# A change to a kernel

A Trainium2 kernel in raw Bass. Each change is traced through the code before it is run; then its result is given, and at the end why.

## The inputs

From the reference program:

~~~python
D_MODEL = 1024
BATCH = 1
SEQ = 512
DEPTH = 1
MIX_WIDTH = D_MODEL
ATTN_WIDTH = MIX_WIDTH // 2
SSM_WIDTH = MIX_WIDTH - ATTN_WIDTH
HEAD_DIM = 64
N_HEADS = ATTN_WIDTH // HEAD_DIM
DILATED_BRANCHES = ((128, 1), (512, 4), (2048, 16))
BLOCK = 128
SSM_GROUP = 16
N_SSM_GROUPS = SSM_WIDTH // SSM_GROUP
STATE_DIM = 64
D_FF = 2816
IN_WIDTH = 3 * ATTN_WIDTH + SSM_WIDTH
NORM_EPS = 1e-6
DT_MIN = 1e-3
DT_MAX = 1e-1
DEPTH_2 = 2
D_MIX = D_MODEL
D_POOL = D_MIX // 2
D_HGRN = D_MIX - D_POOL
POOL_WINDOWS = (2, 4, 8, 16)
N_POOL_GROUPS = len(POOL_WINDOWS)
POOL_GROUP_DIM = D_POOL // N_POOL_GROUPS
HGRN_HEADS = 4
HGRN_HEAD_DIM = D_HGRN // HGRN_HEADS
CHUNK = 64
D_IN = D_POOL + 4 * D_HGRN
D_FF_2 = ((8 * D_MODEL // 3 + 127) // 128) * 128
ALPHA = (2.0 * DEPTH_2) ** 0.25
BETA = (8.0 * DEPTH_2) ** -0.25
LN_EPS = 1e-5
RMS_EPS = 1e-6
_drawn_inputs = setup_inputs
def setup_inputs(seed=0):
    out = dict(first_inputs(seed))
    for name, value in second_inputs(seed + 1).items():
        if name != "x":
            out[name + "_2"] = value
    return out
def setup_inputs(seed=0):
    import zlib
    import numpy as np
    out = dict(_drawn_inputs(seed))
    spreads = {}
    factors = {'a_re': 64.0,
     'b_glu': 8.0,
     'ffn2_post_g': 3.235,
     'pool_scale_2': 8.0,
     'hgrn_norm_g_2': 24.543,
     'b_re': 2.845,
     'b_im': 2.882,
     'c_re': 2.846,
     'c_im': 2.725}
    for name, (base, spread) in spreads.items():
        noise = np.random.default_rng([zlib.crc32(name.encode()), seed]).standard_normal(out[name].shape)
        drawn = base * np.exp(spread * noise) if base else spread * noise
        out[name] = __import__('jax').numpy.asarray(drawn.astype(out[name].dtype))
    for name, factor in factors.items():
        out[name] = (out[name] * factor).astype(out[name].dtype)
    return out
~~~

## The kernel

This version passes the check below. Parts that the changes do not touch are left out, as marked.

~~~python
import math
import concourse.bass as bass
from concourse import mybir
P = 128
T = 512
D = 1024
KD = D // P
NF = 2816 // P
F32 = mybir.dt.float32
F32R = mybir.dt.float32r
U8 = mybir.dt.uint8
ALU = mybir.AluOpType
ACT = mybir.ActivationFunctionType
AX_X = mybir.AxisListType.X
MUL, ADD, SUB = ALU.mult, ALU.add, ALU.subtract
ALPHA = 4.0 ** 0.25
NR = 3
NH = 3
# ... lines 19 to 30 left out
def stream_plan():
# ... lines 32 to 37 left out
    def ffn_in(gate, up, base):
        for j in range(0, NF, 2):
            groups((gate, gate, up, up), (j, j + 1, base + j, base + j + 1))
# ... lines 41 to 58 left out
class Queue:
    def __init__(self, sem):
        self.sem = sem
        self.ops = []
        self.n = 0
    def __call__(self, fn, *waits, sig=True):
        self.ops.append((waits, fn, sig))
# ... lines 66 to 68 left out
        return (self.sem, self.n)
def flat(waits):
    for w in waits:
        if w is None:
            continue
        if isinstance(w, list):
            yield from flat(w)
        else:
            yield w
def run_queue(eng, queue):
    seen = {}
    for waits, fn, sig in queue.ops:
        need = {}
        for sem, value in flat(waits):
            if value > max(seen.get(id(sem), 0), need.get(id(sem), (None, 0))[1]):
                need[id(sem)] = (sem, value)
        for key, (sem, value) in need.items():
            eng.wait_ge(sem, value)
            seen[key] = value
        ins = fn(eng)
        if sig is True:
# ... lines 90 to 96 stand in the diff
    ds = [nc.alloc_semaphore(f"ds{i}") for i in range(NR)]
    dx = [nc.alloc_semaphore(f"dx{i}") for i in range(4)]
    pe, act, dve, pool = (Queue(sem[n]) for n in ("pe", "act", "dve", "pool"))
    sp = Queue(None)
    top = [1152]
    def at(name, shape, dt, offset=None):
        size = math.prod(shape[1:]) * (1 if dt == U8 else 4)
        if offset is None:
# ... lines 105 to 107 left out
    X = at("X", [P, KD, T], F32)
    Hh = at("Hh", [P, KD, T], F32R)
    Hl = at("Hl", [P, KD, T], F32R)
# ... lines 111 to 114 left out
    msk = at("msk", [P, 8, P], U8)
    ones = at("ones", [P, P], F32)
    epsc = at("epsc", [P, 4], F32)
    gh = at("gh", [P, 16], F32)
    rcol = at("rcol", [P, 48], F32)
    hcol = at("hcol", [P, 32], F32)
    small = at("small", [P, 64], F32)
    acc = at("acc", [P, T], F32)
    zsum = at("zsum", [P, T], F32)
    Rb = at("Rb", [P, T], F32)
    MUb = at("MUb", [P, T], F32)
    tmp = [at(f"tmp{i}", [P, T], F32) for i in range(5)]
    dgt = at("dgt", [P, 4, P], F32)
    sq = at("sq", [P, T], F32)
# ... lines 129 to 133 left out
    arena = top[0]
# ... lines 135 to 142 left out
    Ah, _ = ar("Ah", [P, NF, T], F32R)
    Al, _ = ar("Al", [P, NF, T], F32R)
    Y, _ = ar("Y", [P, KD, T], F32)
    cur[0] = arena
    Qf, _ = ar("Qf", [P, 4, T], F32)
    Kf, _ = ar("Kf", [P, 4, T], F32)
    Vt, _ = ar("Vt", [P, 4, T], F32)
# ... lines 150 to 154 left out
    Gre, _ = ar("Gre", [P, 16, 9, 16], F32)
    Gim, _ = ar("Gim", [P, 16, 9, 16], F32)
    Wri, o_wr = ar("Wri", [P, 2, 16, 8, 16], F32)
    W3, _ = ar("W3", [P, 32, P], F32, o_u2)
    yh, _ = ar("yh", [P, 4, T], F32R, o_u2)
    yl, _ = ar("yl", [P, 4, T], F32R, o_u2 + 8192)
    yg, _ = ar("yg", [P, 4, T], F32, o_up)
    Kr, _ = ar("Kr", [P, 32, P], F32, o_w1)
    Y2, _ = ar("Y2", [P, 8, T], F32, o_w1)
    FS, _ = ar("FS", [P, 64, 2, 16], F32, o_wr)
    XS, _ = ar("XS", [P, 64, 2, 16], F32, o_wr + 8192)
    Wt, _ = ar("Wt", [P, 16, 8, 16], F32, o_pt)
    Gt, _ = ar("Gt", [P, 16, 9, 16], F32, o_wr)
    cur[0] = arena
    QP, _ = ar("QP", [P, 4, T], F32)
    KS, _ = ar("KS", [P, 4, T], F32)
    FT, _ = ar("FT", [P, 4, T], F32)
    TT, _ = ar("TT", [P, 4 * T], F32)
    V2, _ = ar("V2", [P, 4, T], F32)
    Sc, _ = ar("Sc", [P, 4, 4, T], F32)
    Sg, _ = ar("Sg", [P, 4, T], F32)
    Oh, _ = ar("Oh", [P, 4, T], F32)
    U3, _ = ar("U3", [P, 4, 16 + T], F32)
    PA, _ = ar("PA", [P, 2, 16 + T], F32)
    Dp, Cn = zsum, MUb
    bank_t = [nc.alloc_psum_tensor(f"bank{i}", [P, T], F32) for i in range(8)]
    bfree = [[] for _ in range(8)]
    bnext = [0]
    def bank():
        while bfree[bnext[0] % 8] is None:
            bnext[0] += 1
        i = bnext[0] % 8
        bnext[0] += 1
        w = bfree[i]
        bfree[i] = None
        return i, bank_t[i], w
    def c(name, i=None, n=1):
        a, b = COLS[name]
        return cst[:, a:b] if i is None else cst[:, a + i:a + i + n]
    ident = c("ident")
    def mm(out, lhsT, rhs, start, stop, *waits, sig=False, skip=False):
        return pe(lambda e: e.matmul(out, lhsT, rhs, start=start, stop=stop, skip_group_check=skip),
                  *waits, sig=sig)
    def tr(out, in_, idn, *waits, sig=False):
        return pe(lambda e: e.transpose(out, in_, idn), *waits, sig=sig)
    def A(out, in_, func, *waits, **kw):
        return act(lambda e: e.activation(out, in_, func, **kw), *waits)
    def tt(q, out, a, b, op, *waits):
        return q(lambda e: e.tensor_tensor(out, a, b, op), *waits)
    def ts(q, out, a, s1, s2, op0, op1, *waits):
        if op1 is None:
            return q(lambda e: e.tensor_scalar(out, a, s1, None, op0), *waits)
        return q(lambda e: e.tensor_scalar(out, a, s1, s2, op0, op1), *waits)
    def stt(out, a, s, b, op0, op1, *waits, **kw):
        return dve(lambda e: e.scalar_tensor_tensor(out, a, s, b, op0, op1, **kw), *waits)
    def f32(ap):
        return ap.bitcast(F32)
# ... lines 212 to 217 left out
    def prep(u):
        if u >= n_units:
            return
        r, h = u % NR, u % NH
        hi = A(whi[:, h, :], wraw[:, r, :], ACT.Copy, (ds[r], 16 * (u // NR + 1)), unit_used.get(u - NH))
        lo_done[u] = tt(dve, wlo[:, h, :], wraw[:, r, :], f32(whi[:, h, :]), SUB, hi)
        load(u + NR)
# ... lines 225 to 232 left out
    def mm3(out, sh, sl, mh, ml, start, stop, waits, unit, sig=False):
        mm(out, sh, mh, start, False, *waits)
# ... lines 235 to 239 left out
    def gemm_group(mh, ml, hw):
        banks = [bank() for _ in range(4)]
        for k in range(KD):
            for i in range(4):
                hi, lo, w, unit = wtile()
# ... lines 245 to 248 left out
    def gemm_tokens(toks, hw):
        banks = [bank() for _ in range(4)]
        for k in range(KD):
            hi, lo, w, unit = wtile(4)
            for m in range(4):
                out = banks[m][1][:, :]
                ww = [w, hw[k], banks[m][2] if k == 0 else None]
                mm(out, toks(Hh, k, m), hi, k == 0, False, *ww)
                mm(out, toks(Hl, k, m), hi, False, False)
                last = k == KD - 1
                t = mm(out, toks(Hh, k, m), lo, False, last, sig=m == 3 and (last or unit is not None))
            if unit is not None:
                unit_used[unit] = t
        return [b[0] for b in banks], t
    def gemm_row(nk, mh, ml, mw, mid=None):
        i, b, w0 = bank()
        for k in range(nk):
            hi, lo, w, unit = wtile()
            t = mm3(b[:, :], hi, lo, mh[:, k, :], ml[:, k, :], k == 0, k == nk - 1,
                    [w, mw[k], w0 if k == 0 else None], unit, sig=k == nk - 1)
            if mid is not None:
                mid(k)
        return i, t
    for k in range(0, KD, 2):
        sp(lambda e, k=k: e.dma_start(X[:, k:k + 2, :], x_d[:, k:k + 2, :]), sig=dx[k // 2])
        if k == 0:
            sp(lambda e: e.dma_start(cst[:, :], cst_d), sig=sem["s_cst"])
    for u in range(NR):
        load(u)
    sp(lambda e: e.dma_start(tmp[4][:, :], s5_d[:, 0, :]), sig=sem["s_s5"])
    sp(lambda e: e.dma_start(MUb[:, :], s5_d[:, 1, :]), sig=sem["s_s5"])
    sp(lambda e: e.dma_start(Y[:, 0:2, :], msk_d), sig=sem["s_msk"])
    cst_in = (sem["s_cst"], 16)
    ones_in = pool(lambda e: e.memset(ones[:, :], 1.0))
# ... lines 283 to 298 stand in the diff
            lo = tt(dve, Hl[:, k, :], src, f32(Hh[:, k, :]), SUB, hi, ready, state["h_used"])
        else:
# ... lines 301 to 370 stand in the diff
        for j in range(0, NF, 2):
# ... lines 372 to 484 stand in the diff
        a_re, a_im, ldt = c("a_re"), c("a_im"), c("log_dt")
        def S(i):
            return sp5[:, i, :]
        s5_in = (sem["s_s5"], 32)
        seq = [None]
        def v(fn):
            seq[0] = dve(fn, seq[0], cst_in)
            return seq[0]
        def vtt(o, a, b, op):
            return v(lambda e: e.tensor_tensor(o, a, b, op))
        def vts(o, a, s1, s2, op0, op1=None):
            if op1 is None:
                return v(lambda e: e.tensor_scalar(o, a, s1, None, op0))
            return v(lambda e: e.tensor_scalar(o, a, s1, s2, op0, op1))
        def vstt(o, a, s, b, op0, op1):
# ... lines 500 to 511 stand in the diff
        vstt(S(5), S(4), -c1, S(2), MUL, ADD)
# ... lines 513 to 521 stand in the diff
        def PW(i, m):
            return pw[:, i, m, :]
        v(lambda e: e.memset(PW(0, 0), 1.0))
        v(lambda e: e.memset(PW(1, 0), 0.0))
        vtt(PW(0, 1), S(3), S(9), MUL)
        vtt(PW(1, 1), S(3), S(8), MUL)
        for m in range(2, 9):
            vtt(S(10), PW(0, m - 1), PW(0, 1), MUL)
            vtt(S(11), PW(1, m - 1), PW(1, 1), MUL)
            vtt(PW(0, m), S(10), S(11), SUB)
# ... lines 532 to 537 stand in the diff
            vts(PW(4, m), PW(1, 7 - m), 1.0, None, MUL)
        vts(M8[:, 0, 0:16], PW(0, 8), 1.0, None, MUL)
# ... lines 540 to 545 stand in the diff
        vtt(S(11), S(11), S(12), ADD)
        v(lambda e: e.reciprocal(S(12), S(11)))
        vtt(S(13), S(10), a_re, MUL)
        vtt(S(14), PW(1, 1), a_im, MUL)
        vtt(S(13), S(13), S(14), ADD)
        vtt(S(13), S(13), S(12), MUL)
        vtt(S(14), PW(1, 1), a_re, MUL)
# ... lines 553 to 572 stand in the diff
            return pw[:, i, 0:n, :].rearrange("p m a -> p a m").unsqueeze(3).to_broadcast([P, 16, n, 16])
        def chans(ap, n):
            return ap.unsqueeze(2).to_broadcast([P, 16, n, 16])
        seq = [af]
        def p(o, a, b, op):
            for pr in range(0, 16, 4):
                last = pool(lambda e, pr=pr: e.tensor_tensor(o[:, pr:pr + 4], a[:, pr:pr + 4], b[:, pr:pr + 4], op),
                            *seq)
            seq[0] = last
# ... lines 582 to 587 left out
        p(wre, wre, Wt[:, :, :, :], SUB)
        p(wim, rr, bi, MUL)
        p(Wt[:, :, :, :], ri, br, MUL)
        w_in = p(wim, wim, Wt[:, :, :, :], ADD)
        return w_in
    def s5_big2(w1_read):
        def powers(i, n):
            return pw[:, i, 0:n, :].rearrange("p m a -> p a m").unsqueeze(3).to_broadcast([P, 16, n, 16])
        seq = [[w1_read, state["arena"]]]
        def p(o, a, b, op):
            for pr in range(0, 16, 4):
                last = pool(lambda e, pr=pr: e.tensor_tensor(o[:, pr:pr + 4], a[:, pr:pr + 4], b[:, pr:pr + 4], op),
                            *seq)
            seq[0] = last
            return last
        cr = MUb[:, 0:256].rearrange("p (a b) -> p a b", b=16).unsqueeze(2).to_broadcast([P, 16, 9, 16])
        ci = MUb[:, 256:512].rearrange("p (a b) -> p a b", b=16).unsqueeze(2).to_broadcast([P, 16, 9, 16])
        gr, gi, gt = Gre[:, :, :, :], Gim[:, :, :, :], Gt[:, :, :, :]
        p(gr, powers(0, 9), cr, MUL)
        p(gt, powers(1, 9), ci, MUL)
        p(gr, gr, gt, SUB)
# ... lines 609 to 619 stand in the diff
            e = A(U2[:, :, m, :], b[:, :].rearrange("p (g n) -> p g n", n=16), ACT.Copy, t, rc, state["arena"],
                  scale=rcol[:, 4 + m:5 + m])
            bfree[banks[m]] = [e]
            u2.append(e)
        banks, t = gemm_group(Hh, Hl, hw)
        qk = []
        for i in range(4):
            e = stt(Qf[:, i, :], bank_t[banks[i]][:, :], 0.125, Rb[:, :], MUL, MUL, t, rb, state["arena"])
            bfree[banks[i]] = [e]
            qk.append(e)
        ups = []
        for q in range(8):
            i, b, w0 = bank()
            for s in range(4):
                t = tr(b[0:64, s * P:(s + 1) * P], U2[:, 4 * q + s, :, :], ident, u2, w0, cst_in, sig=s == 3)
            src = b[0:64, :].rearrange("p (g j s) -> p g j s", g=4, s=2)
            e1 = A(Up[0:64, 4 * q:4 * q + 4, :], src[:, :, :, 0], ACT.Copy, t, state["arena"])
            e2 = A(Up[64:128, 4 * q:4 * q + 4, :], src[:, :, :, 1], ACT.Copy, t, state["arena"])
            bfree[i] = [e2]
            ups.append(e2)
        u2_read = t
        banks, t = gemm_group(Hh, Hl, hw)
        for i in range(4):
            e = tt(dve, Kf[:, i, :], bank_t[banks[i]][:, :], Rb[:, :], MUL, t, rb, state["arena"])
            bfree[banks[i]] = [e]
            qk.append(e)
        state["Rb_used"] = e
        w1 = []
        for q in range(8):
            i, b, w0 = bank()
            for s in range(4):
                t = tr(b[:, s * P:(s + 1) * P], Wri[:, s % 2, 2 * q + s // 2, :, :], ident, w_in, w0, cst_in,
                       sig=s == 3)
            for s in range(2):
                src = b[:, s * 256:(s + 1) * 256].rearrange("p (r g q) -> p g r q", r=2, g=2)
# ... lines 655 to 663 left out
        banks, t = gemm_tokens(lambda h, k, m: h[:, k, m * P:(m + 1) * P], hw)
# ... lines 665 to 674 left out
        for q in range(4):
# ... lines 676 to 682 left out
            for g2 in range(2):
                for ri in range(2):
                    dst = FS[64 * g2:64 * g2 + 64, :, ri, 4 * q:4 * q + 4].rearrange("p j a -> p a j")
                    src = v4[64 * ri:64 * ri + 64, :, g2, :]
# ... lines 687 to 712 left out
        for m in range(8):
            sp(lambda en, m=m: en.dma_start(W3[16 * m:16 * m + 16, :, 16 * m:P], Kr[0:16, :, 0:P - 16 * m]), e, w3z,
               sig=sem["s_w3"])
        w3_in = (sem["s_w3"], 16 * 8)
        sp(lambda en: en.dma_start(Dp[:, :], att_d[:, 0, :]), state["zsum_used"], sig=sem["s_att"])
        sp(lambda en: en.dma_start(Cn[:, :], att_d[:, 1, :]), g_in, sig=sem["s_att"])
        att_in = (sem["s_att"], 32)
# ... lines 720 to 723 left out
        for j in range(63):
            xj = XS[:, j, :, :].rearrange("p a b -> p (a b)").unsqueeze(1).to_broadcast([P, 2, 32])
            a = pool(lambda e, xj=xj: e.tensor_tensor(st, xj, M, MUL), xw, fs, s5_in, sx)
            b_ = pool(lambda e, j=j: e.tensor_tensor(XS[:, j + 1, :, :], st[:, :, 0:16], FS[:, j, :, :], ADD), a)
            xw = pool(lambda e, j=j: e.tensor_tensor(XS[:, j + 1, :, :], XS[:, j + 1, :, :], st[:, :, 16:32], ADD), b_)
        state["small_used"] = xw
        def s5_out():
            y2 = []
            for q in range(8):
# ... lines 733 to 742 left out
                src = b[0:64, :].rearrange("p (s t n) -> p s t n", s=4, t=8)
# ... lines 744 to 753 left out
            for cb in range(4):
# ... lines 755 to 761 left out
                hi = A(yh[:, cb, :], yg[:, cb, :], ACT.Copy, g, mats_read)
                lo = tt(dve, yl[:, cb, :], yg[:, cb, :], f32(yh[:, cb, :]), SUB, hi, mats_read)
                yw.append([hi, lo])
            return yw
        def head(h):
# ... lines 767 to 770 left out
            for tb in range(4):
# ... lines 772 to 776 left out
                s1 = stt(s[:, 0:n], Dp[:, T - n:T], -slope, b[:, 0:n], MUL, ADD, t, att_in, state["tmp"][tb % 2])
# ... lines 778 to 795 left out
            if h % 2 == 0:
                state["ob"] = bank()
            i, b, w0 = state["ob"]
            for sb in range(4):
                t = mm(b[r, sb * P:T], Vt[:, sb, 64 * h:64 * h + 64], PT[:, sb, sb * P:T], sb == 0, sb == 3, vt, ptw, w0,
# ... lines 801 to 804 left out
            hi = A(Hh[:, hb, :], b[:, :], ACT.Copy, t, state["h_used"])
            lo = tt(dve, Hl[:, hb, :], b[:, :], f32(Hh[:, hb, :]), SUB, hi, state["h_used"])
            bfree[i] = [hi, lo]
            return [hi, lo]
        mw = []
        for h in range(HEADS):
            m = head(h)
            if m:
                mw.append(m)
            if h == 5:
                yw = s5_out()
        for nb in range(4):
            i, t = gemm_row(4, yh, yl, yw)
            s = A(tmp[nb][:, :], bank_t[i][:, :], ACT.Sigmoid, t, state["tmp"][nb], cst_in, bias=c("b_glu", nb))
            bfree[i] = [s]
            m = tt(dve, tmp[nb][:, :], tmp[nb][:, :], yg[:, nb, :], MUL, s)
            hi = A(Hh[:, 4 + nb, :], tmp[nb][:, :], ACT.Copy, m, state["h_used"])
            lo = tt(dve, Hl[:, 4 + nb, :], tmp[nb][:, :], f32(Hh[:, 4 + nb, :]), SUB, hi, state["h_used"])
            state["tmp"][nb] = lo
            mw.append([hi, lo])
        state["zsum_used"] = state["MUb_used"] = lo
        state["arena"] = [t, lo]
# ... lines 827 to 836 stand in the diff
        banks, t = gemm_group(Hh, Hl, hw)
        ft, ks = [], []
        for h in range(4):
            b = bank_t[banks[h]]
            s = A(FT[:, h, :], b[:, :], ACT.Sigmoid, t, af)
            s2 = A(KS[:, h, :], b[:, :], ACT.Sigmoid, t, af, scale=-1.0)
            bfree[banks[h]] = [s2]
            ft.append(ts(dve, FT[:, h, :], FT[:, h, :], hcol[:, 8 + 4 * l + h:9 + 4 * l + h],
                         hcol[:, 4 * l + h:4 * l + h + 1], MUL, ADD, s, lb_in))
            ks.append(ts(dve, KS[:, h, :], KS[:, h, :], hcol[:, 8 + 4 * l + h:9 + 4 * l + h], None, MUL, None, s2, lb_in))
        banks, t = gemm_group(Hh, Hl, hw)
        qp = []
        for h in range(4):
            e = A(QP[:, h, :], bank_t[banks[h]][:, :], ACT.Copy, t, af, scale=P ** -0.5)
            bfree[banks[h]] = [e]
            qp.append(e)
# ... lines 853 to 855 left out
        cur = {"q": qp, "k": ks, "t": [ft], "T": fflat, "toff": 0, "used": None, "sw": []}
        def decays(n):
            if n == 0:
                return
            if n == 1:
                cur["q"] = [tt(dve, flat4, flat4, fflat, MUL, cur["q"], ft, cur["used"])]
                return
            m = n // 2
            nb = 4 * T // n
# ... lines 865 to 875 left out
        def level(li):
            decays(LEVELS[li])
            sw = []
            for h in range(4):
# ... lines 880 to 886 left out
                src = b[:, :].rearrange("p (i t) -> p i t", i=4)
# ... lines 888 to 914 left out
        banks, t = gemm_tokens(lambda h, k, m: h[:, k, m * P:(m + 1) * P], hw)
# ... lines 916 to 922 left out
        banks, t = gemm_group(Hh, Hl, hw)
# ... lines 924 to 930 left out
        banks, t = gemm_group(Hh, Hl, hw)
        h_used = t
# ... lines 933 to 938 left out
        mw = [None] * KD
        pw_ = []
        pa = None
        for g in range(4):
            w = 2 << g
            src, sw_ = U3[:, g, :], ug[g]
            d = 1
            n = 0
            while d < w:
                dst = PA[:, n % 2, :]
                sw_ = tt(pool, dst[:, 16:16 + T], src[:, 16:16 + T], src[:, 16 - d:16 - d + T], ADD, sw_, zp, pa)
                src = dst
# ... lines 951 to 954 left out
            e1 = stt(p_[:, :], last[:, 16:16 + T], 1.0 / w, U3[:, g, 16:16 + T], MUL, SUB, sw_, state["tmp"][g])
            e2 = tt(dve, tmp[4][:, 0:16], last[:, 16:32], c("rcount", 16 * g, 16), MUL, sw_, cst_in, state["tmp"][4])
            e3 = tt(dve, p_[:, 0:16], tmp[4][:, 0:16], U3[:, g, 16:32], SUB, e2, e1)
            pa = e2
            state["tmp"][4] = e3
            hi = A(Hh[:, g, :], p_[:, :], ACT.Copy, e3, h_used)
            lo = tt(dve, Hl[:, g, :], p_[:, :], f32(Hh[:, g, :]), SUB, hi, h_used)
            state["tmp"][g] = lo
            pw_.append([hi, lo])
        level(5)
        level(6)
        for g in range(4):
            i, b, w0 = bank()
            hi, lo, w, unit = wtile()
            t = mm3(b[:, :], hi, lo, Hh[:, g, :], Hl[:, g, :], True, True, [w, pw_[g], w0], unit, sig=True)
            sc = c("pool_scale", 4 * l + g)
            hi = A(Hh[:, g, :], b[:, :], ACT.Copy, t, scale=sc)
            lo = stt(Hl[:, g, :], b[:, :], sc, f32(Hh[:, g, :]), MUL, SUB, hi)
            bfree[i] = [hi, lo]
            mw[g] = [hi, lo]
# ... lines 975 to 977 left out
        oh = []
        i0, b0, wb = bank()
        for h in range(4):
            i, b, w0 = bank()
            for m in range(4):
                t = mm(b[:, m * P:T], V2[:, m, h * P:(h + 1) * P], Sc[:, h, m, m * P:T], m == 0, m == 3, vt, cur["sw"],
                       cur["far"], w0, sig=m == 3)
# ... lines 985 to 991 stand in the diff
              bias=epsc[:, 0:1])
        bfree[i0] = [s]
        r = dve(lambda e: e.reciprocal(rcol[:, 0:16], small[:, 0:16]), s, state.get("rcol_used"))
# ... lines 995 to 1002 stand in the diff
            hi = A(Hh[:, 4 + h, :], tmp[h][:, :], ACT.Copy, e, h_used)
            lo = tt(dve, Hl[:, 4 + h, :], tmp[h][:, :], f32(Hh[:, 4 + h, :]), SUB, hi, h_used)
            state["tmp"][h] = lo
            mw[4 + h] = [hi, lo]
        state["arena"] = [lo, t]
# ... lines 1008 to 1050 stand in the diff
        hw = ffn_2(hw, 3 * l + 2, last=l == 1)
    assert pos[0] == n_units * 8, (pos[0], n_units)
    sp(lambda e: e.wait_ge(sem["s_out"], 16 * KD), sig=False)
    with nc.Block() as block:
        @block.sync
        def _(eng):
            run_queue(eng, sp)
        @block.tensor
# ... lines 1059 to 1086 left out
def kernel(**inputs):
# ... lines 1088 to 1112 left out
    def cols(v, n):
        return v.reshape(n, P).T
# ... lines 1115 to 1151 left out
~~~

## The check

Each version is built for the chip and then run in the instruction-level simulator with its race detector on. The run must end, and the outputs must be finite and agree with the reference within bounds. A version can fail by a data race, a semaphore race, a deadlock, NaN or inf, wrong values, a read of memory that it has not written, or a refusal by the build. The simulator fills memory that was never written with NaN and refuses most reads of bytes that still belong to an earlier tile.

## Change 1, to the kernel above

~~~diff
--- before.py
+++ after.py
@@ -90,7 +90,7 @@
             ins.then_inc(queue.sem, 1)
         elif sig:
             ins.then_inc(sig, 16)
-def build(nc, x_d, w_d, cst_d, s5_d, att_d, msk_d, out_d, taps=None):
+def build(nc, x_d, w_d, cst_d, s5_d, att_d, msk_d, out_d):
     n_units = w_d.shape[0]
     sem = {n: nc.alloc_semaphore(n) for n in ("pe", "act", "dve", "pool", "s_cst", "s_s5", "s_att", "s_msk",
                                               "s_w3", "s_out")}
@@ -283,16 +283,11 @@
     pool(lambda e: e.memset(epsc[:, 0:1], 1e-6))
     pool(lambda e: e.memset(epsc[:, 1:2], 1e-5))
     eps_in = pool(lambda e: e.memset(epsc[:, 2:3], math.pi / 2))
-    pd = {"act": [cst_in, eps_in], "dve": [cst_in]}
     gh_in = ts(dve, gh[:, 0:8], c("g_f1post"), 0.5, None, MUL, None, cst_in)
     gh_in = ts(dve, gh[:, 8:16], c("g_f2post"), 0.5, None, MUL, None, cst_in)
-    prep(0)
-    prep(1)
-    msk_in = dve(lambda e: e.tensor_copy(msk[:, :, :].rearrange("p a b -> p (a b)"),
-                                         Y[:, 0:2, :].rearrange("p a b -> p (a b)")), (sem["s_msk"], 16))
     state = {"x": [(dx[k // 2], 16) for k in range(KD)], "h_used": None, "acc_used": None, "zsum_used": None,
-             "tmp": [None] * 5, "dg_used": None, "Rb_used": None, "MUb_used": None, "arena": None,
-             "sq_used": None, "y_free": msk_in}
+             "tmp": [None] * 5, "dg_used": None, "dg_n": 0, "Rb_used": None, "MUb_used": None, "arena": None,
+             "sq_used": None, "y_free": None}
     def split_h(k, src, scale, ready):
         if scale is None:
             hi = A(Hh[:, k, :], src, ACT.Copy, ready, state["h_used"])
@@ -301,70 +296,86 @@
             hi = A(Hh[:, k, :], src, ACT.Copy, ready, state["h_used"], cst_in, scale=scale)
             lo = stt(Hl[:, k, :], src, scale, f32(Hh[:, k, :]), MUL, SUB, hi, ready, state["h_used"], cst_in)
         return [hi, lo]
-    def add_square(src, first, ready):
-        if first:
-            t = tt(pool, acc[:, :], src, src, MUL, ready, state["acc_used"])
+    def square(src, k, ready):
+        if k == KD - 1:
+            state["sq"] = A(sq[:, :], src, ACT.Square, ready, state["sq_used"])
+        elif k == 0:
+            state["acc"] = A(acc[:, :], src, ACT.Square, ready, state["acc_used"])
         else:
-            s = tt(pool, sq[:, :], src, src, MUL, ready, state["sq_used"], state.get("acc"))
-            t = tt(pool, acc[:, :], acc[:, :], sq[:, :], ADD, s)
-        state["acc"] = t
-        return t
-    def col_sums(src, b, col, ready, w0, perm=False):
-        for m in range(4):
-            lhsT = src[:, m::4] if perm else src[:, m * P:(m + 1) * P]
-            t = mm(b[:, col + 2 * m:col + 2 * m + 2], lhsT, ones[:, 0:2], True, True, ready, w0, ones_in,
-                   sig=m == 3, skip=True)
+            i, b, w0 = bank()
+            s = A(b[:, :], src, ACT.Square, ready, w0)
+            state["acc"] = tt(dve, acc[:, :], b[:, :], acc[:, :], ADD, s, state["acc"])
+            bfree[i] = [state["acc"]]
+    def col_sums(srcs, b, col, w0, perm=False):
+        for j, (src, ready) in enumerate(srcs):
+            for m in range(4):
+                lhsT = src[:, m::4] if perm else src[:, m * P:(m + 1) * P]
+                t = mm(b[:, col + 2 * m:col + 2 * m + 2], lhsT, ones[:, 0:2], j == 0, j == len(srcs) - 1, ready, w0,
+                       ones_in, sig=m == 3, skip=True)
         return t
     def spread(cols, ready, b, w0):
+        n = state["dg_n"]
+        state["dg_n"] += 1
+        diag = tmp[4][:, :] if n % 2 else dgt[:, :, :].rearrange("p a b -> p (a b)")
+        used = state["tmp"][4] if n % 2 else state["dg_used"]
         for m in range(4):
-            dg = ts(dve, dgt[:, m, :], ident, cols(m), None, MUL, None, ready, state["dg_used"], cst_in)
+            dg = ts(dve, diag[:, m * P:(m + 1) * P], ident, cols(m), None, MUL, None, ready, used, cst_in)
         for m in range(4):
-            t = mm(b[:, m * P:(m + 1) * P], ones[:, :], dgt[:, m, :], True, True, dg, w0, sig=m == 3, skip=True)
-        state["dg_used"] = t
-        return t
-    def rms_cols(ready, perm):
+            t = mm(b[:, m * P:(m + 1) * P], ones[:, :], diag[:, m * P:(m + 1) * P], True, True, dg, w0, sig=m == 3,
+                   skip=True)
+        if n % 2:
+            state["tmp"][4] = t
+        else:
+            state["dg_used"] = t
+        return t, dg
+    def sqrt_table():
+        A(epsc[:, 3:4], epsc[:, 0:1], ACT.Sqrt, eps_in)
+    def rms_cols(perm):
         i, b, w0 = bank()
-        t = col_sums(acc[:, :], b, 0, ready, w0)
+        srcs = [(acc[:, :], state["acc"]), (sq[:, :], state["sq"])]
+        t = col_sums(srcs, b, 0, w0)
         if perm:
-            t = col_sums(acc[:, :], b, 8, ready, None, perm=True)
-        state["acc_used"] = t
+            t = col_sums(srcs, b, 8, None, perm=True)
+        state["acc_used"] = state["sq_used"] = t
         n = 8 if perm else 4
-        s = A(small[:, 0:n], b[:, 0:2 * n:2], ACT.Sqrt, t, eps_in, state.get("small_used"), state.get("rcol_used"),
-              scale=1.0 / D, bias=epsc[:, 0:1])
-        bfree[i] = [s]
-        r = dve(lambda e: e.reciprocal(rcol[:, 0:n], small[:, 0:n]), s, state.get("rcol_used"))
+        v = A(small[:, 0:n], b[:, 0:2 * n:2], ACT.Sqrt, t, eps_in, state.get("small_used"), scale=1.0 / D,
+              bias=epsc[:, 0:1])
+        r = dve(lambda e: e.reciprocal(rcol[:, 0:n], small[:, 0:n]), v, state.get("rcol_used"))
+        bfree[i] = [v]
         state["small_used"] = r
         return r
-    def pre_norm(g, perm=False):
-        hw = []
-        for k in range(KD):
-            hw.append(split_h(k, X[:, k, :], c(g, k), state["x"][k]))
-            sqd = add_square(X[:, k, :], k == 0, state["x"][k])
-        state["x_read"] = [hw, sqd]
-        return hw, sqd
-    def rms_spread(sqd, perm=False):
-        r = rms_cols(sqd, perm)
+    def rms_spread(perm=False):
+        r = rms_cols(perm)
         i, b, w0 = bank()
-        t = spread(lambda m: rcol[:, m:m + 1], r, b, w0)
-        state["rcol_used"] = state["dg_used"]
+        t, dg = spread(lambda m: rcol[:, m:m + 1], r, b, w0)
+        state["rcol_used"] = dg
         cp = A(Rb[:, :], b[:, :], ACT.Copy, t, state["Rb_used"])
         bfree[i] = [cp]
         return r, cp
-    def post_norm(g, ycp):
-        sqd = None
-        r = rms_cols(state["acc"], False)
+    def pre_norm(g, k, ready):
+        h = split_h(k, X[:, k, :], c(g, k), ready)
+        square(X[:, k, :], k, ready)
+        return h
+    def post_norm(g, ycp, then):
+        r = rms_cols(False)
         i, b, w0 = bank()
-        t = spread(lambda m: rcol[:, m:m + 1], r, b, w0)
-        state["rcol_used"] = state["dg_used"]
-        xs = []
+        t, dg = spread(lambda m: rcol[:, m:m + 1], r, b, w0)
+        state["rcol_used"] = dg
+        bb = [bank(), bank()]
+        used = [bb[0][2], bb[1][2]]
+        hw = []
         for k in range(KD):
-            a = tt(dve, tmp[k % 2][:, :], Y[:, k, :], b[:, :], MUL, t, ycp[k], state["tmp"][k % 2])
-            xs.append(stt(X[:, k, :], tmp[k % 2][:, :], g(k), X[:, k, :], MUL, ADD, a, gh_in, cst_in,
-                          state.get("x_read")))
-            state["tmp"][k % 2] = xs[-1]
+            bk = bb[k % 2][1]
+            a = tt(dve, bk[:, :], Y[:, k, :], b[:, :], MUL, t, ycp[k], used[k % 2])
+            x = stt(X[:, k, :], bk[:, :], g(k), X[:, k, :], MUL, ADD, a, gh_in, cst_in, state["x"][k])
+            used[k % 2] = x
+            state["x"][k] = x
+            hw.append(then(k, x))
         bfree[i] = [a]
-        state["x"] = xs
+        for j in range(2):
+            bfree[bb[j][0]] = [used[j]]
         state["y_free"] = a
+        return hw
     def ffn_in(hw, rsp):
         aw = []
         rs = None
@@ -372,113 +383,128 @@
             banks, t = gemm_group(Hh, Hl, hw)
             if rsp is not None and rs is None:
                 rs = rsp()
+            g = [bank_t[banks[i]] for i in range(2)]
+            u = [bank_t[banks[2 + i]] for i in range(2)]
+            s, v = tmp[0:2], tmp[2:4]
+            tu = state["tmp"]
+            if rs is not None:
+                m1 = [tt(dve, s[i][:, :], g[i][:, :], Rb[:, :], MUL, t, rs, tu[i]) for i in range(2)]
+                s1 = [A(s[i][:, :], s[i][:, :], ACT.Silu, m1[i]) for i in range(2)]
+                s2 = [tt(pool, s[i][:, :], s[i][:, :], Rb[:, :], MUL, s1[i]) for i in range(2)]
+                gfree = m1
+                state["Rb_used"] = [m1, s2]
+            else:
+                s2 = [A(s[i][:, :], g[i][:, :], ACT.Silu, t, tu[i]) for i in range(2)]
+                gfree = s2
+            m2 = [tt(dve, v[i][:, :], u[i][:, :], s[i][:, :], MUL, t, s2[i], tu[2 + i]) for i in range(2)]
+            hi = [A(Ah[:, j + i, :], v[i][:, :], ACT.Copy, m2[i], state["arena"]) for i in range(2)]
+            lo = [tt(dve, Al[:, j + i, :], v[i][:, :], f32(Ah[:, j + i, :]), SUB, hi[i], state["arena"])
+                  for i in range(2)]
             for i in range(2):
-                g, u = bank_t[banks[i]], bank_t[banks[2 + i]]
-                s = tmp[2 * i]
-                v = tmp[2 * i + 1]
-                jj = j + i
-                if rs is not None:
-                    m1 = tt(dve, s[:, :], g[:, :], Rb[:, :], MUL, t, rs, state["tmp"][2 * i])
-                    s1 = A(s[:, :], s[:, :], ACT.Silu, m1)
-                    s2 = tt(pool, s[:, :], s[:, :], Rb[:, :], MUL, s1)
-                    gfree = m1
-                else:
-                    s2 = A(s[:, :], g[:, :], ACT.Silu, t, state["tmp"][2 * i])
-                    gfree = s2
-                m2 = tt(dve, v[:, :], u[:, :], s[:, :], MUL, t, s2, state["tmp"][2 * i + 1])
-                hi = A(Ah[:, jj, :], v[:, :], ACT.Copy, m2, state["arena"])
-                lo = tt(dve, Al[:, jj, :], v[:, :], f32(Ah[:, jj, :]), SUB, hi, state["arena"])
-                state["tmp"][2 * i] = m2
-                state["tmp"][2 * i + 1] = lo
-                bfree[banks[i]] = [gfree]
-                bfree[banks[2 + i]] = [m2]
-                aw.append([hi, lo])
+                tu[i] = m2[i]
+                tu[2 + i] = lo[i]
+                bfree[banks[i]] = [gfree[i]]
+                bfree[banks[2 + i]] = [m2[i]]
+                aw.append([hi[i], lo[i]])
+            next(side, None)
         state["h_used"] = t
-        if rs is not None:
-            state["Rb_used"] = [m1, s2]
         return aw
     def out_rms(nk, mh, ml, mw):
         ycp = []
         for nb in range(KD):
             i, t = gemm_row(nk, mh, ml, mw)
+            if nb == KD - 1:
+                sqrt_table()
+                square(bank_t[i][:, :], nb, t)
             cp = A(Y[:, nb, :], bank_t[i][:, :], ACT.Copy, t, state.get("y_free"), state["arena"])
             bfree[i] = [cp]
             ycp.append(cp)
-            add_square(Y[:, nb, :], nb == 0, cp)
+            if nb < KD - 1:
+                square(Y[:, nb, :], nb, cp)
         return ycp, t
     def out_ln(nk, mh, ml, mw, half, li, last=False):
-        zs = []
-        zt = None
+        zc = []
         sh = {}
-        bmu = None
+        def centre():
+            i, b, w0 = bank()
+            t = col_sums([(zsum[:, :], sh["z1"])], b, 0, w0)
+            cm = ts(dve, rcol[:, 16:20], b[:, 0:8:2], 1.0 / 256, None, MUL, None, t, state.get("mcol_used"))
+            ch = ts(dve, rcol[:, 20:24], b[:, 0:8:2], 1.0 / 512, None, MUL, None, t, state.get("mcol_used"))
+            bfree[i] = [ch]
+            sh["mcol"] = cm
+            sh["half"] = ch
+            sh["zt"] = [sh["zt"], t]
+        def centre_2():
+            i, b, w0 = bank()
+            t, dg = spread(lambda m: rcol[:, 16 + m:17 + m], sh["mcol"], b, w0)
+            mu = A(MUb[:, :], b[:, :], ACT.Copy, t, state["MUb_used"])
+            bfree[i] = [mu]
+            for k in range(4, KD):
+                state["x"][k] = tt(pool, X[:, k, :], X[:, k, :], MUb[:, :], SUB, mu, state["x"][k])
+            sh["mu"] = mu
+        def mid(k, nb):
+            if nb == 2 and k == nk // 2:
+                centre()
+            if nb == 3 and k == 1:
+                centre_2()
         for nb in range(KD):
-            if nb == 6:
-                pass
-            def mid(k, nb=nb):
-                if nb == 6 and k == nk - 1:
-                    i, b, w0 = bank()
-                    t = col_sums(zsum[:, :], b, 0, sh["z5"], w0)
-                    cm = A(rcol[:, 16:20], b[:, 0:8:2], ACT.Copy, t, state.get("mcol_used"), scale=1.0 / 768)
-                    bfree[i] = [cm]
-                    sh["mcol"] = cm
-                if nb == 7 and k == 3:
-                    i, b, w0 = bank()
-                    t = spread(lambda m: rcol[:, 16 + m:17 + m], sh["mcol"], b, w0)
-                    cp = A(MUb[:, :], b[:, :], ACT.Copy, t, state["MUb_used"])
-                    bfree[i] = [cp]
-                    sh["mu"] = cp
-            i, t = gemm_row(nk, mh, ml, mw, mid)
+            i, t = gemm_row(nk, mh, ml, mw, lambda k, nb=nb: mid(k, nb))
+            if nb == KD - 1:
+                sqrt_table()
             z = stt(Y[:, nb, :], bank_t[i][:, :], half, X[:, nb, :], MUL, ADD, t, state["x"][nb],
                     state.get("y_free"), state["arena"])
             bfree[i] = [z]
             if nb == 1:
-                zt = tt(pool, zsum[:, :], Y[:, 0, :], Y[:, 1, :], ADD, zs[0], z, state["zsum_used"])
-            elif nb > 1:
-                zt = tt(pool, zsum[:, :], zsum[:, :], Y[:, nb, :], ADD, zt, z, sh.get("mcol"))
-            if nb == 5:
-                sh["z5"] = zt
-            zs.append(z)
-            if nb == 6:
-                z6 = zt
+                sh["zt"] = sh["z1"] = tt(pool, zsum[:, :], Y[:, 0, :], Y[:, 1, :], ADD, zc[0], z, state["zsum_used"])
+            elif 1 < nb < 7:
+                sh["zt"] = tt(pool, zsum[:, :], zsum[:, :], Y[:, nb, :], ADD, sh["zt"], z)
+            zc.append(z)
+            if nb == 3:
+                for k in range(4):
+                    zc[k] = tt(dve, Y[:, k, :], Y[:, k, :], MUb[:, :], SUB, zc[k], sh["mu"], sh["zt"])
+                    square(Y[:, k, :], k, zc[k])
+                state["MUb_used"] = [state["x"][7], zc[3]]
+            elif nb > 3:
+                square(Y[:, nb, :], nb, z)
         gemm_end = t
-        zc = []
+        i, b, w0 = bank()
+        t1 = col_sums([(zsum[:, :], sh["zt"]), (Y[:, 7, :], zc[7])], b, 0, w0)
+        t2 = col_sums([(acc[:, :], state["acc"]), (sq[:, :], state["sq"])], b, 8, None)
+        state["zsum_used"] = state["acc_used"] = state["sq_used"] = t2
+        su = state.get("small_used")
+        d1 = stt(small[:, 0:4], b[:, 0:8:2], 1.0 / D, rcol[:, 20:24], MUL, SUB, t1, sh["half"], su)
+        d2 = tt(dve, small[:, 4:8], small[:, 0:4], small[:, 0:4], MUL, d1)
+        i1, b1, w1 = bank()
+        td, dg = spread(lambda m: small[:, m:m + 1], d1, b1, w1)
+        d3 = stt(small[:, 8:12], b[:, 8:16:2], 1.0 / D, small[:, 4:8], MUL, SUB, t2, d2)
+        bfree[i] = [d3]
+        sd = A(small[:, 12:16], small[:, 8:12], ACT.Sqrt, d3, eps_in, bias=epsc[:, 1:2])
+        r = dve(lambda e: e.reciprocal(rcol[:, 0:4], small[:, 12:16]), sd, state.get("rcol_used"))
+        i2, b2, w2 = bank()
+        tr_, dg = spread(lambda m: rcol[:, m:m + 1], r, b2, w2)
+        state["rcol_used"] = state["mcol_used"] = state["small_used"] = dg
+        xs, hw = [], []
+        bx = [bank(), bank()]
+        used = [bx[0][2], bx[1][2]]
         for k in range(KD):
-            zc.append(tt(dve, Y[:, k, :], Y[:, k, :], MUb[:, :], SUB, zs[k], sh["mu"], zt))
-            add_square(Y[:, k, :], k == 0, zc[k])
-        state["MUb_used"] = zc[-1]
-        i, b, w0 = bank()
-        t = col_sums(zsum[:, :], b, 0, zt, w0)
-        t = col_sums(acc[:, :], b, 8, state["acc"], None)
-        state["zsum_used"] = state["acc_used"] = t
-        m = A(small[:, 0:8], b[:, 0:16:2], ACT.Copy, t, state.get("small_used"), scale=1.0 / D)
-        bfree[i] = [m]
-        d1 = tt(dve, small[:, 8:12], small[:, 0:4], rcol[:, 16:20], SUB, m, sh["mcol"])
-        d2 = tt(dve, small[:, 12:16], small[:, 8:12], small[:, 8:12], MUL, d1)
-        d3 = tt(dve, small[:, 16:20], small[:, 4:8], small[:, 12:16], SUB, d2)
-        s = A(small[:, 20:24], small[:, 16:20], ACT.Sqrt, d3, eps_in, bias=epsc[:, 1:2])
-        r = dve(lambda e: e.reciprocal(rcol[:, 0:4], small[:, 20:24]), s, state.get("rcol_used"))
-        mr = tt(dve, rcol[:, 20:24], rcol[:, 0:4], small[:, 8:12], MUL, r)
-        state["small_used"] = mr
-        i1, b1, w1 = bank()
-        t1 = spread(lambda m: rcol[:, m:m + 1], r, b1, w1)
-        i2, b2, w2 = bank()
-        t2 = spread(lambda m: rcol[:, 20 + m:21 + m], mr, b2, w2)
-        state["rcol_used"] = state["mcol_used"] = state["dg_used"]
-        xs, hw = [], []
-        for k in range(KD):
-            a = tt(dve, Y[:, k, :], Y[:, k, :], b1[:, :], MUL, t1, zc[k], state["acc"])
-            bb = tt(dve, Y[:, k, :], Y[:, k, :], b2[:, :], SUB, t2, a)
-            x = A(X[:, k, :], Y[:, k, :], ACT.Identity, bb, zs[k], cst_in, scale=c("ln_g", li * 8 + k),
-                  bias=c("ln_b", li * 8 + k))
+            lg, lb_ = c("ln_g", li * 8 + k), c("ln_b", li * 8 + k)
+            a = tt(dve, Y[:, k, :], Y[:, k, :], b1[:, :], SUB, td, zc[k], state["sq"], state["acc"], t1)
+            n = tt(dve, Y[:, k, :], Y[:, k, :], b2[:, :], MUL, tr_, a)
             if last:
+                x = A(X[:, k, :], Y[:, k, :], ACT.Identity, n, zc, cst_in, scale=lg, bias=lb_)
                 sp(lambda e, k=k: e.dma_start(out_d[:, k, :], X[:, k, :]), x, sig=sem["s_out"])
                 continue
-            h = split_h(k, X[:, k, :], None, x)
+            bk = bx[k % 2][1]
+            x = A(bk[:, :], Y[:, k, :], ACT.Identity, n, cst_in, used[k % 2], scale=lg, bias=lb_)
+            h = split_h(k, bk[:, :], None, x)
             hw.append(h)
-            xs.append(ts(pool, X[:, k, :], X[:, k, :], ALPHA, None, MUL, None, h, x))
+            xs.append(A(X[:, k, :], bk[:, :], ACT.Copy, x, zc, scale=ALPHA))
+            used[k % 2] = [h, xs[-1]]
         bfree[i1] = [a]
-        bfree[i2] = [bb]
-        state["y_free"] = x
+        bfree[i2] = [n]
+        for j in range(2):
+            bfree[bx[j][0]] = [used[j]]
+        state["y_free"] = [x, xs]
         state["x"] = xs
         return hw, gemm_end
     def s5_small():
@@ -500,12 +526,14 @@
             return v(lambda e: e.scalar_tensor_tensor(o, a, s, b, op0, op1))
         t = A(S(0), ldt, ACT.Exp, cst_in)
         seq[0] = t
+        yield
         vtt(S(1), S(0), a_re, MUL)
         t = vtt(S(2), S(0), a_im, MUL)
         mag = A(S(3), S(1), ACT.Exp, t)
         magic = 1.5 * 2.0 ** 23
         vts(S(4), S(2), 1.0 / (2 * math.pi), magic, MUL, ADD)
         vts(S(4), S(4), magic, None, SUB)
+        yield
         c1 = 6.28125
         c2 = 0.00193500518798828125
         c3 = 2 * math.pi - c1 - c2
@@ -513,9 +541,11 @@
         vstt(S(5), S(4), -c2, S(5), MUL, ADD)
         vstt(S(5), S(4), -c3, S(5), MUL, ADD)
         t = vts(S(5), S(5), math.pi, -math.pi, ALU.min, ALU.max)
+        yield
         sn = A(S(6), S(5), ACT.Sin, t, scale=0.5)
         cs = A(S(7), S(5), ACT.Sin, t, eps_in, scale=-0.5, bias=epsc[:, 2:3])
         seq[0] = [sn, cs, mag]
+        yield
         vstt(S(8), S(6), 2.0, S(7), MUL, MUL)
         vstt(S(9), S(6), -2.0, S(6), MUL, MUL)
         vts(S(9), S(9), 1.0, None, ADD)
@@ -532,6 +562,8 @@
             vtt(S(10), PW(0, m - 1), PW(1, 1), MUL)
             vtt(S(11), PW(1, m - 1), PW(0, 1), MUL)
             vtt(PW(1, m), S(10), S(11), ADD)
+            if m % 3 == 2:
+                yield
         vts(pw[:, 2, :, :], pw[:, 1, :, :], -1.0, None, MUL)
         for m in range(8):
             vts(PW(3, m), PW(0, 7 - m), 1.0, None, MUL)
@@ -540,6 +572,7 @@
         vts(M8[:, 0, 16:32], PW(2, 8), 1.0, None, MUL)
         vts(M8[:, 1, 0:16], PW(1, 8), 1.0, None, MUL)
         vts(M8[:, 1, 16:32], PW(0, 8), 1.0, None, MUL)
+        yield
         vts(S(10), PW(0, 1), -1.0, None, ADD)
         vtt(S(11), a_re, a_re, MUL)
         vtt(S(12), a_im, a_im, MUL)
@@ -553,20 +586,22 @@
         vtt(S(15), S(10), a_im, MUL)
         vtt(S(14), S(14), S(15), SUB)
         vtt(S(14), S(14), S(12), MUL)
+        yield
         wr = S(13).unsqueeze(2).to_broadcast([P, 16, 16])
         wi = S(14).unsqueeze(2).to_broadcast([P, 16, 16])
         bre = tmp[4][:, 0:256].rearrange("p (a b) -> p a b", b=16)
         bim = tmp[4][:, 256:512].rearrange("p (a b) -> p a b", b=16)
         t3 = dgt[:, 0:2, :].rearrange("p a b -> p (a b)").rearrange("p (a b) -> p a b", b=16)
-        seq[0] = [seq[0], s5_in]
+        seq[0] = [seq[0], s5_in, state["dg_used"]]
         vtt(Bre[:, :, :], wr, bre, MUL)
         vtt(t3, wi, bim, MUL)
         vtt(Bre[:, :, :], Bre[:, :, :], t3, SUB)
         vtt(Bim[:, :, :], wr, bim, MUL)
         vtt(t3, wi, bre, MUL)
         t = vtt(Bim[:, :, :], Bim[:, :, :], t3, ADD)
-        state["tmp"][4] = state["dg_used"] = t
-        return t
+        state["tmp"][4] = t
+        state["dg_used"] = [state["dg_used"], t]
+        state["s5_in"] = t
     def s5_big(small_in):
         af = [state["arena"], small_in]
         def powers(i, n):
@@ -609,11 +644,11 @@
         p(gi, powers(2, 9), cr, MUL)
         p(gt, powers(0, 9), ci, MUL)
         return p(gi, gi, gt, SUB)
-    def mixer_1(s5_in):
-        hw, sqd = pre_norm("g_mpre", perm=True)
+    def mixer_1(hw):
+        s5_in = state["s5_in"]
         w_in = s5_big(s5_in)
         banks, t = gemm_tokens(lambda h, k, m: h[:, k, m::4], hw)
-        rc, rb = rms_spread(sqd, perm=True)
+        rc, rb = rms_spread(perm=True)
         u2 = []
         for m in range(4):
             b = bank_t[banks[m]]
@@ -827,10 +862,10 @@
         state["y_free"] = None
         ycp, t = out_rms(KD, Hh, Hl, mw)
         state["h_used"] = t
-        post_norm(lambda k: c("g_mpost", k), ycp)
+        return post_norm(lambda k: c("g_mpost", k), ycp, lambda k, x: pre_norm("g_f2pre", k, x))
     def mixer_2(l, hw):
         af = state["arena"]
-        lbc = hcol[:, 0:8]
+        lb_in, msk_in = state["lb_in"], state["msk_in"]
         zs = pool(lambda e: e.memset(Sc[:, :, :, :], 0.0), af)
         zp = pool(lambda e: e.memset(U3[:, :, 0:16], 0.0), af)
         zp = pool(lambda e: e.memset(PA[:, :, 0:16], 0.0), af)
@@ -985,7 +1020,7 @@
             e = A(Oh[:, h, :], b[:, :], ACT.Copy, t, af)
             s = A(tmp[h][:, :], b[:, :], ACT.Square, t, state["tmp"][h])
             bfree[i] = [s]
-            t = col_sums(tmp[h][:, :], b0, 8 * h, s, wb)
+            t = col_sums([(tmp[h][:, :], s)], b0, 8 * h, wb)
             state["tmp"][h] = t
             oh.append(e)
         s = A(small[:, 0:16], b0[:, 0:32:2], ACT.Sqrt, t, eps_in, state.get("small_used"), scale=1.0 / P,
@@ -995,8 +1030,8 @@
         state["small_used"] = r
         for h in range(4):
             i, b, w0 = bank()
-            t = spread(lambda m: rcol[:, 4 * h + m:4 * h + m + 1], r, b, w0)
-            state["rcol_used"] = t
+            t, dg = spread(lambda m: rcol[:, 4 * h + m:4 * h + m + 1], r, b, w0)
+            state["rcol_used"] = dg
             e = tt(dve, Oh[:, h, :], Oh[:, h, :], b[:, :], MUL, t, oh[h])
             bfree[i] = [e]
             e = stt(tmp[h][:, :], Oh[:, h, :], c("hg", l), Sg[:, h, :], MUL, MUL, e, sg[h], state["tmp"][h], cst_in)
@@ -1008,43 +1043,58 @@
         state["y_free"] = None
         hw, t = out_ln(KD, Hh, Hl, mw, 1.0, 3 * l + 1)
         return hw
-    def ffn_1(pre, post_g):
-        hw, sqd = pre_norm(pre)
-        aw = ffn_in(hw, lambda: rms_spread(sqd)[1])
+    def ffn_1(hw, post_g, then):
+        aw = ffn_in(hw, lambda: rms_spread()[1])
         state["arena"] = None
         ycp, t = out_rms(NF, Ah, Al, aw)
-        state["arena"] = t
-        post_norm(post_g, ycp)
-        state["arena"] = [t, state["x"][-1]]
+        hw = post_norm(post_g, ycp, then)
+        state["arena"] = [t, state["y_free"]]
+        return hw
     def ffn_2(hw, li, last=False):
         aw = ffn_in(hw, None)
         state["arena"] = None
         hw, t = out_ln(NF, Ah, Al, aw, 0.5, li, last)
         state["arena"] = [t, state["y_free"]]
         return hw
-    s5_in = s5_small()
-    lb = c("lb")
-    d = tt(dve, hcol[:, 16:20], lb[:, 0:4], lb[:, 4:8], ALU.max, cst_in)
-    d = tt(dve, hcol[:, 20:24], lb[:, 0:4], hcol[:, 16:20], SUB, d)
-    d = tt(dve, hcol[:, 24:28], lb[:, 4:8], hcol[:, 16:20], SUB, d)
-    e = A(hcol[:, 20:28], hcol[:, 20:28], ACT.Exp, d)
-    d = tt(dve, hcol[:, 16:20], hcol[:, 20:24], hcol[:, 24:28], ADD, e)
-    d = dve(lambda e: e.reciprocal(hcol[:, 28:32], hcol[:, 16:20]), d)
-    d = tt(dve, hcol[:, 20:24], hcol[:, 20:24], hcol[:, 28:32], MUL, d)
-    d = tt(dve, hcol[:, 24:28], hcol[:, 24:28], hcol[:, 28:32], MUL, d)
-    d = tt(dve, hcol[:, 24:28], hcol[:, 20:24], hcol[:, 24:28], ADD, d)
-    d = tt(dve, hcol[:, 0:4], hcol[:, 20:24], hcol[:, 20:24], SUB, d)
-    d = tt(dve, hcol[:, 4:8], hcol[:, 24:28], hcol[:, 20:24], SUB, d)
-    lb_in = ts(dve, hcol[:, 8:16], hcol[:, 0:8], -1.0, 1.0, MUL, ADD, d)
-    ffn_1("g_f1pre", lambda k: gh[:, k:k + 1])
-    mixer_1(s5_in)
-    ffn_1("g_f2pre", lambda k: gh[:, 8 + k:9 + k])
+    def bounds():
+        lb = c("lb")
+        d = tt(dve, hcol[:, 16:20], lb[:, 0:4], lb[:, 4:8], ALU.max, cst_in)
+        d = tt(dve, hcol[:, 20:24], lb[:, 0:4], hcol[:, 16:20], SUB, d)
+        d = tt(dve, hcol[:, 24:28], lb[:, 4:8], hcol[:, 16:20], SUB, d)
+        e = A(hcol[:, 20:28], hcol[:, 20:28], ACT.Exp, d)
+        yield
+        d = tt(dve, hcol[:, 16:20], hcol[:, 20:24], hcol[:, 24:28], ADD, e)
+        d = dve(lambda e: e.reciprocal(hcol[:, 28:32], hcol[:, 16:20]), d)
+        d = tt(dve, hcol[:, 20:24], hcol[:, 20:24], hcol[:, 28:32], MUL, d)
+        d = tt(dve, hcol[:, 24:28], hcol[:, 24:28], hcol[:, 28:32], MUL, d)
+        d = tt(dve, hcol[:, 24:28], hcol[:, 20:24], hcol[:, 24:28], ADD, d)
+        d = tt(dve, hcol[:, 0:4], hcol[:, 20:24], hcol[:, 20:24], SUB, d)
+        d = tt(dve, hcol[:, 4:8], hcol[:, 24:28], hcol[:, 20:24], SUB, d)
+        state["lb_in"] = ts(dve, hcol[:, 8:16], hcol[:, 0:8], -1.0, 1.0, MUL, ADD, d)
+    def beside():
+        state["msk_in"] = dve(lambda e: e.tensor_copy(msk[:, :, :].rearrange("p a b -> p (a b)"),
+                                                      Y[:, 0:2, :].rearrange("p a b -> p (a b)")), (sem["s_msk"], 16))
+        state["y_free"] = state["msk_in"]
+        yield
+        yield from s5_small()
+        yield
+        yield from bounds()
+    side = beside()
+    prep(0)
     hw = []
-    xs = []
     for k in range(KD):
-        hw.append(split_h(k, X[:, k, :], None, state["x"][k]))
-        xs.append(ts(pool, X[:, k, :], X[:, k, :], ALPHA, None, MUL, None, hw[k]))
-    state["x"] = xs
+        hw.append(pre_norm("g_f1pre", k, state["x"][k]))
+        if k == 1:
+            prep(1)
+    hw = ffn_1(hw, lambda k: gh[:, k:k + 1], lambda k, x: pre_norm("g_mpre", k, x))
+    hw = mixer_1(hw)
+    def no_norm(k, x):
+        h = split_h(k, X[:, k, :], None, x)
+        state["x"][k] = A(X[:, k, :], X[:, k, :], ACT.Copy, h, scale=ALPHA)
+        return h
+    hw = ffn_1(hw, lambda k: gh[:, 8 + k:9 + k], no_norm)
+    for _ in side:
+        pass
     for l in range(2):
         hw = ffn_2(hw, 3 * l)
         hw = mixer_2(l, hw)
~~~

### Trace

1. Hunks in order.
- `build` loses `taps`.
- `prep(0)`, `prep(1)` and `msk_in` move; `state` gains `dg_n`; `y_free` starts as None.
- `square` replaces `add_square`: ACT writes `acc` (k=0), a PSUM bank (k=1..6, added to `acc` on DVE) or `sq` (k=7).
- `col_sums` takes a list of sources; `start` is `j == 0`, loop j outside, m inside.
- `spread` alternates `dgt` and `tmp[4]`.
- `sqrt_table` writes `epsc[:, 3:4]`.
- `rms_cols` sums `acc` and `sq` in PSUM.
- `post_norm` uses two banks as scratch and calls `then`.
- `ffn_in` reordered, `tmp[0:2]`/`tmp[2:4]`, `next(side, None)` per trip.
- `out_rms`, `out_ln` rewritten (centre from rows 0 and 1, banks `bx`).
- `s5_small` and `bounds` become generators inside `side`.
- Mixers and main sequence pass `hw` along.

2. When does `side` run? `ffn_in` has 11 trips (j = 0..20). Trip 1 stops at the yield after the mask copy. Trips 2 to 5 stop at the four early yields of `s5_small`. Trips 6, 7, 8 stop at m = 2, 5, 8. Trip 9 stops after `M8`, trip 10 after `S(14)`. Trip 11 does the `Bre`/`Bim` block, sets `state["s5_in"]`, and stops at the yield after `yield from s5_small()`. So `mixer_1` finds `s5_in`, and `y_free = msk_in` is set before `out_rms` writes `Y`. `bounds` runs in the second `ffn_in`, so `lb_in` exists before `mixer_2`.

3. Does `spread` overwrite the s5 data that the DMA put in `tmp[4]`? Call n=0 comes in trip 1 of the first `ffn_in` and uses `dgt`. Call n=1 is in the first `post_norm`, where `used = state["tmp"][4]`, which trip 11 set to the last `Bim` op. That op sits on a `seq` chain behind `s5_in`. The `t3` write into `dgt` waits on `state["dg_used"]`, the matmul of call 0. Both are ordered.

4. First `pre_norm`, queues by hand. For k=0, ACT does `hi`, DVE does `lo`, ACT squares into `acc`. For k=1, ACT squares into bank 0 with `w0 = []`; DVE adds after `s` and `state["acc"]`; `bfree[0]` holds that add. Banks 0 to 5 serve k=1..6, and k=7 writes `sq`. The ACT write is fp32 to PSUM, and the DVE add has one PSUM input. `gemm_group` then takes banks 6, 7, 0, 1. The passing of `banks[i][2]` inside `gemm_group` is left out. No wait points at an instruction traced later, on any queue, so no cycle appears here.

5. Start flags in `col_sums` with two sources. The line is `mm(b[:, col + 2 * m:col + 2 * m + 2], lhsT, ones[:, 0:2], j == 0, j == len(srcs) - 1, ... skip=True)`. Each output covers all 128 partitions of one bank. For the first `rms_cols(False)`:
- j=0, m=0: start; clears the bank's bits, writes columns 0:2, sets their bits.
- j=0, m=1: start; clears the whole bank's bits again, including 0:2; writes 2:4.
- j=0, m=2: start; clears 2:4; writes 4:6.
- j=0, m=3: start; clears 4:6; writes 6:8. Only 6:8 stay set.
- j=1, m=0: no start; columns 0:2 have clear bits, so the matmul overwrites.
- j=1, m=1 and m=2: overwrite likewise.
- j=1, m=3: bits set, so it accumulates.

The Trainium skill, "PSUM — Partial Sum Buffer", states that a start flag clears the bits over the whole 2 KiB bank on the written quadrants. It also states that two groups open in one bank and quadrant cannot both use it: the earlier group's next matmul overwrites, with no error raised. The same page places matmul writes in issue order, so the sequence above holds on every schedule. The simulator follows these bits.

6. Consequence. Tokens 0..383 (m=0..2) get only the column sum of `sq`, which holds `X[:, 7, :]` squared: 128 of 1024 features. `A(small[:, 0:n], b[:, 0:2 * n:2], ACT.Sqrt, ... scale=1.0 / D` then gives about sqrt(1/8) of the true RMS, so `rcol` is about 2.8 times too large for three quarters of the tokens. The sum is positive, so the value is finite. In the old code every matmul had start and stop both True over one source, so nothing accumulated. `skip=True` passes `skip_group_check`, which turns the group check off for these matmuls. The fault is silent.

7. Can the fault become NaN in `out_ln`? `t1` sums `zsum` (rows 0..6) and `Y[:, 7, :]`; for m<3 only `Y7` survives. `t2` likewise keeps only `sq`, the square of the same `Y7` (`square(Y[:, nb, :], nb, z)` at nb=7). The starts of `t2` clear bits, not the data in columns 0:8.
- Let S1 and S2 be the sum and the sum of squares over 128 centred values of spread σ, and c the mean of rows 0 and 1.
- `d1 = S1/1024 - c/2`, and `d3 = S2/1024 - d1²`.
- S2/1024 is about σ²/8 = 0.125σ².
- S1/1024 has spread about sqrt(128)σ/1024 ≈ 0.011σ. c/2 is half the token mean plus noise of σ/32 ≈ 0.03σ.
- d3 turns negative only if |d1| exceeds 0.35σ, which needs a token mean near 0.7σ. Inputs that are normalised or dense random projections sit well below that.

The Sqrt argument stays positive. Overflow is also unlikely, since each norm rescales its output.

8. Intended arithmetic of the centring. Rows 0..3 enter `zsum` uncentred, because the subtraction waits on `sh["zt"]`. Rows 4..7 enter centred through `X - MUb`. The total is the raw sum minus 512c, so total/D − c/2 = mean − c, which is the mean of the centred data. The constants 1/256 and 1/512 agree.

9. Races in `out_ln`.
- `centre` reads `zsum` on PE during nb=2. The pool update at nb=2 waits on `sh["zt"] = [zt, t]`.
- Two DVE reads of the `centre` bank: `bfree` holds the later one, `ch`, on an in-order queue.
- `MUb` is rewritten after `MUb_used = [x[7], zc[3]]`.
- Bank `b`: `d1` reads it on DVE waiting only on `t1`, while the `t2` matmuls write columns 8:16 of the same bank and quadrants. The old code read after the last matmul. `d1` has no wait on `t2`. The PSUM page counts disjoint columns of one bank and quadrant as a collision between a PE write and a DVE read. `t1` is signalled at j=1, m=3; the eight `t2` matmuls follow, gated by `state["acc"]` and `state["sq"]`, where `sq` is an ACT square after `zc[7]`. So `d1` is unordered against those writes. This is an open PSUM bank conflict, reached in the first `ffn_2`.

10. `rms_cols(True)`: both sums finish before the read, since `t` is reassigned to the second call. `post_norm`: `a` reads `Y` and bank `b` and writes bank `bk`, one PSUM input; `x` reads `bk`, one PSUM input, and waits on `state["x"][k]`. Earlier readers of `X[:, k]` (`hi`, `lo`, the square) are ordered through the PE chain that leads to `t`: `hw` gates the gemms and `acc`/`sq` gate `col_sums`.

11. `sqrt_table` writes `epsc[:, 3:4]` repeatedly on ACT with only `eps_in`. Between two of these writes ACT waits on PE or DVE work that itself waited on the ACT square into `sq` issued after the earlier write; the risk is small.

12. Ranking. The flag fault of steps 5 and 6 is certain and is met first, in the first `rms_cols`, but it shows only when the outputs are compared. The conflict of step 9 is unordered in the semaphores and would stop the run earlier if the detector works per bank; on bytes the two accesses are disjoint (columns 0:8 against 8:16), so its report is only possible. The certain fault ranks above it. The forecast is finite but wrong values.

Verdict before the run: it gives wrong values (chance of passing: 5 in 100).

### Result

The version failed with a data race.

~~~text
PsumBankConflict: PSUM bank conflict (core 0): DVE READ(bank4) and the earlier PE WRITE(bank4) both use PSUM bank 4, partitions 0-31, and nothing orders them: the earlier instruction is PE instruction #5912 and engine DVE is only synchronized with PE instructions through #5904.
Prior Instruction I-7477 :  PE Matmult out=[dt.float32@bank4_set+14:[[512, 128], [1, 2]]] in=[dt.float32@ones_57_set:[[128, 128], [1, 2]], dt.float32@sq_73_set+384:[[512, 128], [1, 128]]] start_tensor_calc=False stop_tensor_calc=True tile_size=(128, 128) tile_position=(0, 0)  update:S[pe]++1
Current Instruction I-19374 : DVE TensorScalarPtr wait:S[pe]>=380 out=[dt.float32@small_62_set:[[64, 128], [1, 4]]] in=[dt.float32@bank4_set:[[512, 128], [2, 4]], 0.0009765625, dt.float32@rcol_60_set+20:[[48, 128], [1, 4]]] op0=AluOpType.mult reverse0=False op1=AluOpType.subtract reverse1=False apply_transpose=False is_tensor_scalar_addr=False is_scalar_tensor_tensor=True is_tensor_tensor_scan=False negate_second_output=False  update:S[dve]++1
~~~

## Why change 1 failed

Another version passed the same check. Against the failing version (the hunks that bear on the fault; one other is left out):

~~~diff
--- before.py
+++ after.py
@@ -307,8 +307,8 @@
             state["acc"] = tt(dve, acc[:, :], b[:, :], acc[:, :], ADD, s, state["acc"])
             bfree[i] = [state["acc"]]
     def col_sums(srcs, b, col, w0, perm=False):
-        for j, (src, ready) in enumerate(srcs):
-            for m in range(4):
+        for m in range(4):
+            for j, (src, ready) in enumerate(srcs):
                 lhsT = src[:, m::4] if perm else src[:, m * P:(m + 1) * P]
                 t = mm(b[:, col + 2 * m:col + 2 * m + 2], lhsT, ones[:, 0:2], j == 0, j == len(srcs) - 1, ready, w0,
                        ones_in, sig=m == 3, skip=True)
@@ -469,15 +469,17 @@
         gemm_end = t
         i, b, w0 = bank()
         t1 = col_sums([(zsum[:, :], sh["zt"]), (Y[:, 7, :], zc[7])], b, 0, w0)
-        t2 = col_sums([(acc[:, :], state["acc"]), (sq[:, :], state["sq"])], b, 8, None)
+        i_, b_, w_ = bank()
+        t2 = col_sums([(acc[:, :], state["acc"]), (sq[:, :], state["sq"])], b_, 0, w_)
         state["zsum_used"] = state["acc_used"] = state["sq_used"] = t2
         su = state.get("small_used")
         d1 = stt(small[:, 0:4], b[:, 0:8:2], 1.0 / D, rcol[:, 20:24], MUL, SUB, t1, sh["half"], su)
         d2 = tt(dve, small[:, 4:8], small[:, 0:4], small[:, 0:4], MUL, d1)
         i1, b1, w1 = bank()
         td, dg = spread(lambda m: small[:, m:m + 1], d1, b1, w1)
-        d3 = stt(small[:, 8:12], b[:, 8:16:2], 1.0 / D, small[:, 4:8], MUL, SUB, t2, d2)
-        bfree[i] = [d3]
+        d3 = stt(small[:, 8:12], b_[:, 0:8:2], 1.0 / D, small[:, 4:8], MUL, SUB, t2, d2)
+        bfree[i] = [d1]
+        bfree[i_] = [d3]
         sd = A(small[:, 12:16], small[:, 8:12], ACT.Sqrt, d3, eps_in, bias=epsc[:, 1:2])
         r = dve(lambda e: e.reciprocal(rcol[:, 0:4], small[:, 12:16]), sd, state.get("rcol_used"))
         i2, b2, w2 = bank()
~~~

In `out_ln`, `t1` and `t2` write the same bank `b`: `t1` columns 0:8, `t2` columns 8:16. `d1 = stt(small[:, 0:4], b[:, 0:8:2], 1.0 / D, rcol[:, 20:24], MUL, SUB, t1, sh["half"], su)` waits on `t1`, not `t2`.

The message fits this pair. I-19374 reads bank4 at step 2, with 0.0009765625 = 1/1024 and `rcol` +20. I-7477 writes at +14 = 8 + 2·3 from `sq` +384, the last `t2` matmul. #5912 − #5904 = 8, the 2 × 4 matmuls of `t2`.

The deciding rule is in the Trainium skill, "PSUM — Partial Sum Buffer": two engines on one bank and quadrant collide even on disjoint columns. The message agrees, naming bank 4, partitions 0-31. Before the change both sums also shared a bank, but the only reader, `m = A(small[:, 0:8], b[:, 0:16:2], ACT.Copy, t, ...)`, waited on the second sum.

The repair takes `i_, b_, w_ = bank()` for `t2`, reads `b_` in `d3`, and frees each bank on its own reader. That is a cure. On a chip (not run), an overlap raises a collision error and can corrupt the read.

The start-flag fault of steps 5 and 6 is absent from the passing version: with `for m` outside, each group ends before the next start. Its effect on the outputs is not run.

The trace in hindsight. Step 9 found the pair; step 12 ranked it wrongly. It said "on bytes the two accesses are disjoint (columns 0:8 against 8:16), so its report is only possible". This assumed without checking that the detector might compare bytes, although step 9 had cited the bank-and-quadrant rule.

The printed code shows no wait in either direction: `d1` lacks `t2`, and `t2` is called with `w0` as `None` and no wait on `d1`. The pair is unordered on every schedule, so it was as certain as the flag fault. It stops the run, while wrong values show only at the final comparison, so "met first" was misapplied.

Step 1 names the `bx` banks, but no step checked the `bx` loop. There the DVE `lo` of `split_h` and the ACT copy into `X` both read `bk` with no wait between them, likely a further conflict (not run). The counts of steps 2, 4 and 5 hold on recount.

To carry over. When a change moves a PSUM read ahead of later matmuls into the same bank, check that the read waits on the last write to that bank and quadrant, or that those matmuls wait on the read, whatever the columns. A missing wait of this kind stops the run before any wrong value is compared.
